# A change to a kernel

A Trainium2 kernel in raw Bass. Each change is traced through the code before it is run; then its result is given, and at the end why.

## The inputs

From the reference program:

~~~python
D_MODEL = 1024
BATCH = 1
SEQ = 256
DEPTH = 1
CHUNK = 64
ATTN_HEADS = 8
ATTN_KV_HEADS = 2
HEAD_DIM = 64
ATTN_WIDTH = ATTN_HEADS * HEAD_DIM
KV_WIDTH = ATTN_KV_HEADS * HEAD_DIM
ATTN_SCALE = HEAD_DIM ** -0.5
IDX_HEADS = 4
IDX_DIM = 64
IDX_ROPE_DIM = 32
IDX_SCALE = (IDX_HEADS ** -0.5) * (IDX_DIM ** -0.5)
IDX_TOPK_MAX = 256
QUERY_BLOCK = 128
POOL_GROUPS = 4
POOL_WINDOWS = (2, 4, 8, 16)
POOL_WIDTH = 512
POOL_GROUP_DIM = POOL_WIDTH // POOL_GROUPS
N_EXPERTS = 32
TOP_K = 4
EXPERT_DIM = D_MODEL
SWIGLU_ALPHA = 1.702
SWIGLU_LIMIT = 7.0
EXPERT_BLOCK = 256
ROPE_THETA = 10000.0
NORM_EPS = 1e-6
IN_SPLITS = (ATTN_WIDTH, KV_WIDTH, KV_WIDTH, IDX_HEADS * IDX_DIM, IDX_DIM, IDX_HEADS, POOL_WIDTH, D_MODEL, D_MODEL)
IN_WIDTH = ATTN_WIDTH + 2 * KV_WIDTH + IDX_HEADS * IDX_DIM + IDX_DIM + IDX_HEADS + POOL_WIDTH + 2 * D_MODEL
kernel_name = "hybrid_dsa_pool_moe_block"
_drawn_inputs = setup_inputs
def setup_inputs(seed: int = 0) -> dict:
    key = jax.random.key(seed)
    ks = jax.random.split(key, 24)
    L = DEPTH
    def normal(k, shape, scale):
        return jax.random.normal(k, shape, jnp.float32) * scale
    x = normal(ks[0], (BATCH, SEQ, D_MODEL), 1.0)
    offsets = jax.random.randint(ks[1], (BATCH, 1), 0, 16, dtype=jnp.int32) * CHUNK
    positions = jnp.arange(SEQ, dtype=jnp.int32)[None, :] + offsets
    return {
        "x": x,
        "positions": positions,
        "norm1_g": 1.0 + normal(ks[2], (L, D_MODEL), 0.05),
        "w_in": normal(ks[3], (L, D_MODEL, IN_WIDTH), D_MODEL ** -0.5),
        "q_norm_g": 1.0 + normal(ks[4], (L, HEAD_DIM), 0.05),
        "k_norm_g": 1.0 + normal(ks[5], (L, HEAD_DIM), 0.05),
        "idx_k_norm_g": 1.0 + normal(ks[6], (L, IDX_DIM), 0.05),
        "idx_k_norm_b": normal(ks[7], (L, IDX_DIM), 0.05),
        "w_branch_attn": normal(ks[8], (L, ATTN_WIDTH, D_MODEL), ATTN_WIDTH ** -0.5),
        "pool_mix_w": normal(ks[9], (L, POOL_GROUPS, POOL_GROUP_DIM, POOL_GROUP_DIM), POOL_GROUP_DIM ** -0.5),
        "pool_scale": 1.0 + normal(ks[10], (L, POOL_WIDTH), 0.05),
        "w_branch_pool": normal(ks[11], (L, POOL_WIDTH, D_MODEL), POOL_WIDTH ** -0.5),
        "w_out": normal(ks[12], (L, D_MODEL, D_MODEL), D_MODEL ** -0.5),
        "norm2_g": 1.0 + normal(ks[13], (L, D_MODEL), 0.05),
        "router_w": normal(ks[14], (L, D_MODEL, N_EXPERTS), D_MODEL ** -0.5),
        "router_b": normal(ks[15], (L, N_EXPERTS), 0.01),
        "w_gate_up": normal(ks[16], (L, N_EXPERTS, D_MODEL, 2 * EXPERT_DIM), D_MODEL ** -0.5),
        "b_gate_up": normal(ks[17], (L, N_EXPERTS, 2 * EXPERT_DIM), 0.02),
        "w_down": normal(ks[18], (L, N_EXPERTS, EXPERT_DIM, D_MODEL), EXPERT_DIM ** -0.5),
        "b_down": normal(ks[19], (L, N_EXPERTS, D_MODEL), 0.02),
    }
def setup_inputs(seed=0):
    import zlib
    import numpy as np
    out = dict(_drawn_inputs(seed))
    spreads = {}
    factors = {'q_norm_g': 2.762, 'b_gate_up': 5.549, 'b_down': 6.459}
    for name, (base, spread) in spreads.items():
        noise = np.random.default_rng([zlib.crc32(name.encode()), seed]).standard_normal(out[name].shape)
        drawn = base * np.exp(spread * noise) if base else spread * noise
        out[name] = __import__('jax').numpy.asarray(drawn.astype(out[name].dtype))
    for name, factor in factors.items():
        out[name] = (out[name] * factor).astype(out[name].dtype)
    return out
~~~

## The kernel

This version passes the check below. Parts that the changes do not touch are left out, as marked.

~~~python
import concourse.bass as bass
from concourse import mybir
from contextlib import ExitStack
P = 128
SEQ = 256
D = 1024
NB = SEQ // P
KC = D // P
HEADS, KV, HD = 8, 2, 64
IH, ID, IROPE = 4, 64, 32
CHUNK = 64
N_SEL = 64
GROUPS, PW = 4, 512
WINDOWS = (2, 4, 8, 16)
E, TOPK = 32, 4
T = 64
PAIRS = E // 2
BANK = 512
# ... lines 19 to 24 left out
K_IDENT, K_TRI, K_ONES, K_IOTA, K_INVF = 0, 128, 256, 384, 448
# ... lines 26 to 28 left out
P_G1, P_PS, P_G2 = 0, 8, 12
P_W = 20
GU_SLOTS, DN_SLOTS = 8, 2
SLOTS = GU_SLOTS + DN_SLOTS
HALVES = 12
PRE_UNITS = 24
UW = 4096
HW = 2048
# ... lines 37 to 48 left out
def block_kernel(nc, x_d, pos_d, w_in, w_a, w_b, w_out, mix_d, router_d, w_gu, w_dn, b_dn,
# ... lines 50 to 55 left out
    with ctx:
        def sb(name, width, dt=f32, parts=P):
            return ctx.enter_context(nc.sbuf_tensor(name, [parts, width], dt))
        def sem(name):
            return ctx.enter_context(nc.semaphore(name))
        def v3(ap, a):
            return ap.rearrange("p (a n) -> p a n", a=a)
# ... lines 63 to 67 left out
        half = [slot[s // 2][:, HW * (s % 2):HW * (s % 2) + HW] for s in range(HALVES)]
# ... lines 69 to 81 left out
        xgT_t, selb = scr[:, 4096:5120], scr[:, 5120:5376]
# ... lines 83 to 86 left out
        cols = sb("cols", P_W)
        bgu_t = sb("bgu", E * KC * 2)
        small = sb("small", 256)
        x_t = sb("x", NB * D)
        xn_t = sb("xn", NB * D)
        posi = sb("posi", NB, i32)
        n_t = sb("n_iter", 1, i32)
        rank_t = sb("rank", NB * E)
        g2_t = sb("g2", KC)
        gat_t = sb("gates", NB * E)
        ident = consts[:, K_IDENT:K_IDENT + P]
        tri = consts[:, K_TRI:K_TRI + P]
        ones = consts[:, K_ONES:K_ONES + P]
        iota = consts[:, K_IOTA:K_IOTA + T]
        invf = consts[:, K_INVF:K_INVF + 32]
        x = v3(x_t[:, :], NB)
        xn = v3(xn_t[:, :], NB)
        hT = v3(hT_t[:, :], KC)
# ... lines 105 to 127 left out
        sel = selb.rearrange("p (b e s) -> p b e s", b=NB, e=2)
        selg = [t.rearrange("p (e d s) -> p e d s", e=2, d=2) for t in selgb]
        rank, gat = v3(rank_t[:, :], NB), v3(gat_t[:, :], NB)
        bgu = bgu_t[:, :].rearrange("p (e c g) -> p e c g", e=E, c=KC)
        bd_sb, gatesT = dsb[0:E, :], selgT[0:E, 0:SEQ]
        rw = v3(selgT[:, 0:KC * E], KC)
        bank = [ctx.enter_context(nc.psum_tensor(f"bank{j}", [P, BANK], f32)) for j in range(8)]
        PAIR_BANKS = [(0, 1), (2, 3), (4, 5)]
        TB = [bank[6], bank[7]]
        GB, DB, TU, XY, SB = bank[0:2], bank[2], [bank[3], bank[6]], bank[4:6], bank[7]
        unit_in = [sem(f"unit_in{s}") for s in range(HALVES)]
        unit_used = [sem(f"unit_used{s}") for s in range(HALVES)]
        gu_in = [sem(f"gu_in{s}") for s in range(GU_SLOTS)]
# ... lines 141 to 147 stand in the diff
        dve_step = sem("dve_step")
        xn_ready = sem("xn_ready")
        t_ready = sem("t_ready")
        t_read = [sem("t_read0"), sem("t_read1")]
        job_ready, job_read = sem("job_ready"), sem("job_read")
        ms_ready, root_ready = sem("ms_ready"), sem("root_ready")
        trig_arg, trig_ready = sem("trig_arg"), sem("trig_ready")
        roped = sem("roped")
        relu_ready, relu_used = sem("relu_ready"), sem("relu_used")
        mixedT_ready = sem("mixedT_ready")
        att_masked, att_exp, prob_ready = sem("att_masked"), sem("att_exp"), sem("prob_ready")
        merged_ready, x2_ready = sem("merged_ready"), sem("x2_ready")
        lg_ready, ex_ready, gates_ready = sem("lg_ready"), sem("ex_ready"), sem("gates_ready")
        n_ready = sem("n_ready")
# ... lines 162 to 167 stand in the diff
        clipped = sem("clipped")
        sig_ready, act_ready = sem("sig_ready"), sem("act_ready")
        up_ready, prod_ready = sem("up_ready"), sem("prod_ready")
        d_done, d_copied = dn_used[1], sem("d_copied")
        JOBS = ["T0", "T1", "S", "X0", "X1", "Y0", "Y1", "Y2", "Y3"]
        done = {j: sem(f"{j}_done") for j in JOBS}
        read = {j: sem(f"{j}_read") for j in JOBS}
        groups = [(C_K, 512), (C_KI, 68), (C_Q, 512), (C_POOL, 512),
                  (C_GA, 512), (C_GA + 512, 512), (C_GP, 512), (C_GP + 512, 512)]
        def pre_unit_src(u):
            if u < 16:
                c0, n = groups[u // 2]
# ... lines 180 to 182 left out
            r = (u - r0) * 2 * P
            return w[r:r + 2 * P, :].rearrange("(k p) n -> p k n", p=P), 2 * D
        def gu_src(e, i):
            return w_gu[bass.ds(e * D + i * 2 * P, 2 * P), :].rearrange("(p k) n -> p (k n)", k=2)
        def dn_src(e, j):
# ... lines 188 to 207 stand in the diff
            def load_gu(i, e):
                sp.dma_start(gu_slot[i][:, :], gu_src(e, i % 4)).then_inc(gu_in[i], 16)
            def load_dn(j, e):
# ... lines 211 to 217 stand in the diff
                pre_unit(u)
            for j in range(DN_SLOTS):
                sp.sem_inc(dn_in[j], 16)
            for s in range(2):
                halves_used(s)
                load_gu(s, 0)
            sp.wait_ge(t_ready, TJ_O + 2)
# ... lines 225 to 228 left out
            sp.wait_ge(job_ready, 2 * (BJ_WA + NB))
# ... lines 230 to 232 left out
            sp.wait_ge(job_ready, 2 * (BJ_WB + NB))
# ... lines 234 to 239 left out
            with sp.Fori(0, n - 1) as it:
                this = sp.snap(2 * (it % PAIRS))
                after = sp.snap(2 * ((it + 1) % PAIRS))
                q = sp.snap(it + 1)
                q2 = sp.snap(2 * it + 2)
                q3 = sp.snap(2 * it + 3)
# ... lines 246 to 254 left out
                for j in range(DN_SLOTS):
                    sp.wait_ge(dn_used[j], q3)
                    load_dn(j, after)
            last = sp.snap(2 * n)
            for j in range(DN_SLOTS):
                sp.wait_ge(dn_used[j], last)
                load_dn(j, E - 1)
            credit = sp.snap(n + 1)
            for j in range(4):
                b, h = j // 2, j % 2
                sp.wait_ge(read[f"Y{j}"], credit)
                sp.dma_start(out_d[b * P:(b + 1) * P, 512 * h:512 * h + 512], x[:, b, 512 * h:512 * h + 512]).then_inc(out_done, 16)
            sp.wait_ge(out_done, 64)
        @block.gpsimd
        def _(pool_e):
            pool_e.wait_ge(unit_in[0], 16)
            pool_e.dma_start(consts[:, P:K_W], consts_d[:, P:K_W]).then_inc(small_in, 16)
            pool_e.dma_start(rows[:, :], rows_d.to_broadcast([P, R_W])).then_inc(small_in, 16)
            pool_e.dma_start(posi[:, :], pos_d).then_inc(small_in, 16)
            pool_e.wait_ge(unit_in[2], 16)
# ... lines 275 to 280 stand in the diff
            pool_e.dma_start(rw, router_d.rearrange("(k p) e -> p k e", p=P)).then_inc(rw_in, 16)
        @block.scalar
        def _(act):
            def root(col, n, which):
                act.wait_ge(ms_ready, which)
                nc.scalar.activation(small[:, col:col + n], small[:, col:col + n], ACT.Sqrt).then_inc(root_ready, 1)
            act.dma_start(ident, consts_d[:, 0:P]).then_inc(ident_in, 16)
            act.dma_start(cols[:, :], cols_d).then_inc(cols_in, 16)
            for s in (*gu_copied, act_ready, d_copied, d_copied, read["T0"], read["T1"], read["S"]):
                act.sem_inc(s, 1)
            for b in range(NB):
                act.wait_ge(x_in[b], 16)
                nc.scalar.activation(xn[:, b, :], x[:, b, :], ACT.Square, accum_out=small[:, 128 + b:129 + b]).then_inc(xn_ready, 1)
# ... lines 294 to 347 left out
            for j in range(2):
                tcopy(TJ_MIX + j, mixedT[:, 2 * j:2 * j + 2, :])
            for b in range(NB):
                tcopy(TJ_O + b, attnT[:, :, b * P:b * P + P])
# ... lines 352 to 358 stand in the diff
                act.wait_ge(xn_ready, NB + 2 * b + 1)
                nc.scalar.activation(xn[:, b, :], x[:, b, :], ACT.Copy, scale=small[:, 128 + b:129 + b]).then_inc(xn_ready, 1)
            for b in range(NB):
                act.wait_ge(lg_ready, b + 1)
                nc.scalar.activation(rr[:, 128 + 32 * b:160 + 32 * b], rr[:, 40 * b:40 * b + E], ACT.Exp,
                                     bias=small[:, 190 + b:191 + b]).then_inc(ex_ready, 1)
            act.wait_ge(gatesT_ready, NB)
            nc.scalar.activation(gatesT, SB[0:E, 0:SEQ], ACT.Copy).then_inc(gatesT_read, 1)
# ... lines 367 to 370 left out
            def sigmoid(count):
                act.wait_ge(clipped, count)
                nc.scalar.activation(sg, gu1[:, :, 0, :], ACT.Sigmoid, scale=ALPHA).then_inc(sig_ready, 1)
            def copy_d(e, count):
                act.wait_ge(d_done, count)
                nc.scalar.activation(dsb[:, 512 * e:512 * e + 512], DB[:, :], ACT.Copy).then_inc(d_copied, 1)
            def pair(q, q1, q2, q3, last):
                act.wait_ge(done["S"], q)
                nc.scalar.activation(selgT, SB[:, :], ACT.Copy).then_inc(read["S"], 1)
                copy_gu(1, q, q2)
                sigmoid(q2)
                copy_d(0, q2)
                if not last:
                    copy_gu(0, q1, q3)
                    sigmoid(q3)
                copy_d(1, q3)
# ... lines 387 to 395 left out
        def _(dve):
            steps = [0]
            def step(ins):
                steps[0] += 1
                ins.then_inc(dve_step, 1)
                dve.wait_ge(dve_step, steps[0])
# ... lines 402 to 407 left out
            def gained(j, c0, b, gain):
                dve.wait_ge(t_ready, j + 1)
                g = cols[:, gain + c0:gain + c0 + 4].unsqueeze(2).to_broadcast([P, 4, P])
                V.tensor_tensor(hT[:, c0:c0 + 4, b * P:b * P + P], v3(TB[j % 2][:, :], 4), g, ALU.mult).then_inc(t_read[j % 2], 1)
            dve.wait_ge(cols_in, 16)
            for j in range(4):
                gained(TJ_X + j, 4 * (j % 2), j // 2, P_G1)
            dve.wait_ge(xn_ready, NB)
# ... lines 416 to 422 left out
            step(V.tensor_scalar(angs[4], angs[2], MAGIC, None, ALU.add))
            step(V.tensor_scalar(angs[2], angs[4], MAGIC, None, ALU.subtract))
            for part in two_pi_parts():
                step(V.scalar_tensor_tensor(out=angs[0], in0=angs[2], scalar=-part, in1=angs[0], op0=ALU.mult, op1=ALU.add))
# ... lines 427 to 437 stand in the diff
                cb = cos[:, :, ::stride].unsqueeze(2).to_broadcast([P, NB, nh, half])
                sb_ = sin[:, :, ::stride].unsqueeze(2).to_broadcast([P, NB, nh, half])
                x1, x2 = src[:, :, :, 0:half], src[:, :, :, half:2 * half]
                t = [r[:, 0:NB * nh * half].rearrange("p (b h n) -> p b h n", b=NB, h=nh) for r in rtmp]
# ... lines 442 to 445 left out
                for o in outs:
                    V.tensor_tensor(o[:, :, :, 0:half], t[0], t[1], ALU.subtract)
                    ins = V.tensor_tensor(o[:, :, :, half:2 * half], t[2], t[3], ALU.add)
# ... lines 449 to 461 left out
            q4 = qq.rearrange("p b (h n) -> p b h n", h=HEADS)
# ... lines 463 to 494 left out
            for b in range(NB):
                nk = P * (b + 1)
                short_read(dve, (TJ_L0, TJ_L1)[b] + 2)
                step(V.tensor_scalar(score[:, b, 0:nk], relu[:, 0, 0:nk], wi3[:, b, 0:1], None, ALU.mult))
                for h in range(1, IH):
                    ins = V.scalar_tensor_tensor(out=score[:, b, 0:nk], in0=relu[:, h, 0:nk], scalar=wi3[:, b, h:h + 1],
# ... lines 501 to 513 left out
            for b in range(NB):
                nk = P * (b + 1)
# ... lines 516 to 529 left out
            for b in range(NB):
                nk = P * (b + 1)
# ... lines 532 to 547 left out
            def gated(j0, b, gate):
                j = j0 + b
                for h in range(2):
                    dve.wait_ge(job_ready, 2 * j + 1 + h)
                    V.tensor_tensor(gate[:, b, 512 * h:512 * h + 512], bank[PAIR_BANKS[j % 3][h]][:, :],
                                    gate[:, b, 512 * h:512 * h + 512], ALU.mult).then_inc(job_read, 1)
            for b in range(NB):
                gated(BJ_WA, b, siga)
            for b in range(NB):
                gated(BJ_WB, b, sigp)
                dve.wait_ge(job_read, 2 * (BJ_WB + b) + 2)
                V.tensor_tensor(siga[:, b, :], siga[:, b, :], sigp[:, b, :], ALU.add).then_inc(merged_ready, 1)
# ... lines 560 to 562 left out
            rex = v3(rr[:, 128:192], NB)
            rwork = v3(rr[:, 512:592], NB)
            msk = v3(rr[:, 640:704], NB)
            gex = v3(rr[:, 704:768], NB)
            notm = v3(rr[:, 768:832], NB)
# ... lines 568 to 583 stand in the diff
                j = TJ_R[b]
                dve.wait_ge(t_ready, j + 1)
                V.scalar_tensor_tensor(out=lgp[:, b, 0:E], in0=TB[j % 2][:, 0:E], scalar=small[:, 128 + b:129 + b],
                                       in1=rows[:, R_RB:R_RB + E], op0=ALU.mult, op1=ALU.add).then_inc(t_read[j % 2], 1)
                dve.wait_ge(t_read[j % 2], j // 2 + 1)
                step(V.max(out=tops[:, 8 * b:8 * b + 8], in_=lgp[:, b, 0:E]))
                step(V.memset(tops[:, 8 * b + TOPK:8 * b + 8], PAD))
                step(V.match_replace(out=rwork[:, b, :], in_to_replace=tops[:, 8 * b:8 * b + 8], in_values=lgp[:, b, :], imm_value=REPL))
# ... lines 592 to 619 stand in the diff
            for r in (2, 3):
                step(V.scalar_tensor_tensor(out=small[:, 223:224], in0=cnt, scalar=float(r * T), in1=small[:, 223:224], op0=ALU.is_gt, op1=ALU.add))
            V.tensor_scalar(n_t[:, :], small[:, 223:224], float(PAIRS), float(PAIRS), ALU.mult, ALU.add).then_inc(n_ready, 1)
            dve.wait_ge(n_ready, 1)
            def make_gates():
                dve.wait_ge(ex_ready, 2)
                step(V.tensor_tensor(gex, rex, msk, ALU.mult))
                step(V.tensor_reduce(out=small[:, 220:222], in_=gex, op=ALU.add, axis=AX))
                step(V.reciprocal(small[:, 220:222], small[:, 220:222]))
                V.tensor_tensor(gat, gex, small[:, 220:222].unsqueeze(2).to_broadcast([P, NB, E]), ALU.mult).then_inc(gates_ready, 1)
                dve.wait_ge(gates_ready, 1)
            def take_xgT(count):
                for h in range(2):
# ... lines 633 to 640 stand in the diff
                    g = gat[:, b, bass.ds(2 * p, 2)].unsqueeze(2).unsqueeze(2).to_broadcast([P, 2, 2, T])
                    V.tensor_tensor(selg[b], sel[:, b, :, :].unsqueeze(2).to_broadcast([P, 2, 2, T]),
                                    g, ALU.mult).then_inc(selg_ready, 1)
                rk = rank[:, :, bass.ds(2 * p, 2)]
                V.tensor_scalar(rk, rk, float(T), None, ALU.subtract).then_inc(rank_down, 1)
                dve.wait_ge(selg_ready, made2)
                dve.wait_ge(rank_down, made)
                dve.wait_ge(done["X1"], made)
# ... lines 649 to 651 left out
            def swiglu(e, expert, cnt, cnt1):
                for h in range(2):
                    dve.wait_ge(done[f"T{h}"], cnt)
                    bias = bgu[:, bass.ds(expert, 1), 4 * h:4 * h + 4, :].rearrange("p e c g -> p (e c) g")
                    V.tensor_tensor(gu1[:, 4 * h:4 * h + 4, :, :], v4(TU[h][:, :], 4, 2),
                                    bias.unsqueeze(3).to_broadcast([P, 4, 2, T]), ALU.add).then_inc(read[f"T{h}"], 1)
                for h in range(2):
                    dve.wait_ge(read[f"T{h}"], cnt1)
# ... lines 660 to 663 left out
                V.scalar_tensor_tensor(out=up1, in0=up1, scalar=1.0, in1=gu1[:, :, 0, :],
                                       op0=ALU.add, op1=ALU.mult).then_inc(prod_ready, 1)
                dve.wait_ge(prod_ready, cnt)
                dve.wait_ge(sig_ready, cnt)
                V.tensor_tensor(actT[e], up1, sg, ALU.mult).then_inc(act_ready, 1)
                dve.wait_ge(act_ready, cnt1)
            def add_to_x(count):
                for j in range(4):
                    b, h = j // 2, j % 2
                    dve.wait_ge(done[f"Y{j}"], count)
                    V.tensor_tensor(x[:, b, 512 * h:512 * h + 512], XY[h][:, :], x[:, b, 512 * h:512 * h + 512],
                                    ALU.add).then_inc(read[f"Y{j}"], 1)
            def pair(here, after, after2, q, q1, q2, q3, q4, last):
                add_to_x(q)
                copy_gu(1, q)
                if not last:
                    take_xgT(q1)
                swiglu(1, 2 * here + 1, q2, q3)
# ... lines 682 to 694 stand in the diff
            with dve.Fori(1, n - 1) as it:
                pair(dve.snap(it % PAIRS), dve.snap((it + 1) % PAIRS), dve.snap((it + 2) % PAIRS), dve.snap(it + 1),
                     dve.snap(it + 2), dve.snap(2 * it + 2), dve.snap(2 * it + 3), dve.snap(2 * it + 4), False)
            pair(PAIRS - 1, None, None, n, None, dve.snap(2 * n), dve.snap(2 * n + 1), None, True)
            add_to_x(dve.snap(n + 1))
        @block.tensor
        def _(pe):
            MM = nc.tensor.matmul
            for j in range(DN_SLOTS):
                pe.sem_inc(dn_used[j], 1)
            tj = [0]
            def t_job(j):
                assert j == tj[0], (j, tj[0])
                tj[0] += 1
                if j >= 2:
                    pe.wait_ge(t_read[j % 2], j // 2)
                return TB[j % 2]
            def transposes(j, srcs):
                dst = t_job(j)
                for k, s in enumerate(srcs):
                    ins = nc.tensor.transpose(dst[:, k * P:k * P + P], s, ident)
                ins.then_inc(t_ready, 1)
            def unit(u):
                s = u % HALVES
                pe.wait_ge(unit_in[s], 16 * (u // HALVES + 1))
                return half[s]
            def free_unit(u, ins):
                ins.then_inc(unit_used[u % HALVES], 1)
            def free_banks(j):
                if j >= 3:
                    pe.wait_ge(job_read, 2 * (j - 2))
            def projection(j, between=None):
                free_banks(j)
                n = groups[j][1]
                for half in range(2):
                    u = 2 * j + half
                    w = v3(unit(u)[:, 0:4 * n], 4)
                    for b in range(NB):
                        for k in range(4):
# ... lines 734 to 736 left out
                            if between is not None and (half, b, k) == (0, 0, 1):
                                between()
                        if between is not None and (half, b) == (0, 0):
                            short_read(pe, TJ_X + 4)
                        if half == 0 and b == 1:
# ... lines 742 to 750 stand in the diff
                for k in range(nk):
                    for at, call in between:
                        if k == at:
                            call()
                    u = u0 + k // 2
                    w = v3(unit(u)[:, :], 2)
                    for h in range(2):
                        ins = MM(bank[PAIR_BANKS[j % 3][h]][:, :], lhs[:, k, b * P:b * P + P], w[:, k % 2, 512 * h:512 * h + 512],
                                 start=k == 0, stop=k == nk - 1)
                        if k == nk - 1:
# ... lines 761 to 792 stand in the diff
            transposes(TJ_K, [kdup[:, b, kv, :] for b in range(NB) for kv in range(KV)])
            pe.wait_ge(roped, 3)
            transposes(TJ_QI, [kvqi[:, b, 256 + P * g:256 + P * g + P] for b in range(NB) for g in range(2)])
            transposes(TJ_KI, [kidup[:, b, :] for b in range(NB)])
            short_read(pe, TJ_KI + 1)
            for b in range(NB):
                nk = P * (b + 1)
                for par in range(2):
                    dst = t_job((TJ_L0, TJ_L1)[b] + par)
# ... lines 802 to 806 left out
                    ins.then_inc(t_ready, 1)
# ... lines 808 to 813 left out
            for b in range(NB):
                nk = P * (b + 1)
                per = BANK // nk
                for g in range(HEADS // per):
                    dst = t_job((TJ_S0 if b == 0 else TJ_S1) + g)
# ... lines 819 to 835 left out
            for j in range(2):
                dst = t_job(TJ_MIX + j)
# ... lines 838 to 843 left out
            for b in range(NB):
                dst = t_job(TJ_O + b)
# ... lines 846 to 852 left out
                ins.then_inc(t_ready, 1)
            for j in range(2):
                dst = t_job(TJ_POOL + j)
# ... lines 856 to 858 left out
                ins.then_inc(t_ready, 1)
            for b in range(NB):
                branch(b, BJ_WA, 16, 4, attnT)
            short_read(pe, TJ_POOL + 2)
            for b in range(NB):
                branch(b, BJ_WB, 18, 4, pooledT)
            def turn_merged(b):
# ... lines 866 to 904 stand in the diff
                        for b in range(NB):
                            ins = MM(XY[h][:, k * P:k * P + P], xn[:, b, c0:c0 + 2 * P - 1:2], selb[:, b * P:b * P + P],
                                     start=b == 0, stop=b == NB - 1)
                    ins.then_inc(done[f"X{h}"], 1)
            def gates_turned():
                pe.wait_ge(gates_ready, 1)
                for b in range(NB):
                    MM(SB[0:E, b * P:b * P + P], gat[:, b, :], ident, start=True, stop=True).then_inc(gatesT_ready, 1)
            def bias():
                pe.wait_ge(gatesT_read, 1)
                pe.wait_ge(bd_in, 16)
                for j in range(4):
                    b, h = j // 2, j % 2
                    pe.wait_ge(read[f"X{h}"] if b == 0 else read[f"Y{h}"], 1)
                    MM(XY[h][:, :], gatesT[:, b * P:b * P + P], bd_sb[:, 512 * h:512 * h + 512],
                       start=True, stop=True).then_inc(done[f"Y{j}"], 1)
            def scatter(freed, freed_by, own, turned, copied):
                pe.wait_ge(d_copied, copied)
                pe.wait_ge(read["S"], turned)
# ... lines 924 to 943 left out
            def gate_up(e, landed, copied, taken, between):
                for h in range(2):
                    pe.wait_ge(gu_copied[h], copied)
                for k in range(KC):
                    s = 4 * e + k // 2
                    if e == 0 and k % 4 == 0:
                        pe.wait_ge(read[f"X{k // 4}"], taken)
                    if k % 2 == 0:
                        pe.wait_ge(gu_in[s], landed)
                    for h in range(2):
                        for g in range(2):
                            c0 = HW * (k % 2) + D * g + 512 * h
                            ins = MM(GB[h][T * g:T * g + T, :], xgT[:, k, T * e:T * e + T],
                                     gu_slot[s][:, c0:c0 + 512], start=k == 0, stop=k == KC - 1)
                    if k % 2 == 1:
                        ins.then_inc(gu_used[s], 1)
                    for at, call in between:
                        if k == at:
                            call()
            def turn(copied, freed):
                for h in range(2):
                    pe.wait_ge(gu_copied[h], copied)
                    pe.wait_ge(read[f"T{h}"], freed)
                    for k in range(4):
                        c0 = 512 * h + k
                        ins = nc.tensor.transpose(TU[h][:, k * P:k * P + P], gu_sb[:, c0:c0 + 4 * P - 3:4], ident)
                    ins.then_inc(done[f"T{h}"], 1)
# ... lines 971 to 981 left out
            def pair(count, turn_no, y, last):
                q, q1 = count(turn_no + 0), count(turn_no + 1)
                q2, q3, q4 = count(2 * turn_no), count(2 * turn_no + 1), count(2 * turn_no + 2)
                in1, in2 = count(16 * turn_no), count(16 * turn_no + 16)
# ... lines 986 to 992 stand in the diff
                down(0, 1, dn_a, q2, q2)
                if not last:
                    gate_up(0, in2, q3, q1, ())
                down(1, 0, dn_b, q3, q3)
                if not last:
                    turn(q4, q3)
# ... lines 999 to 1008 stand in the diff
            with pe.Fori(2, n) as it:
                pair(pe.snap, it, scatter_before, False)
            pair(pe.snap, n, scatter_before, True)
            scatter(pe.snap(n + 0), "Y", pe.snap(n + 1), pe.snap(n + 1), pe.snap(2 * n + 2))
# ... lines 1013 to 1028 left out
def kernel(**inputs):
# ... lines 1030 to 1036 left out
    cols = np.concatenate([a["norm1_g"].reshape(KC, P).T, a["pool_scale"].reshape(GROUPS, P).T,
# ... lines 1038 to 1054 left out
~~~

## The check

Each version is built for the chip and then run in the instruction-level simulator with its race detector on. The run must end, and the outputs must be finite and agree with the reference within bounds. A version can fail by a data race, a semaphore race, a deadlock, NaN or inf, wrong values, a read of memory that it has not written, or a refusal by the build. The simulator fills memory that was never written with NaN and refuses most reads of bytes that still belong to an earlier tile. The race detector takes semaphore waits and drains, with what follows from them, as order. Queue order serves between TensorE's matmuls and transposes, except in the row-tile case below; on another engine it does not order a compute instruction's write after an earlier compute instruction's read, whatever the distance. It also counts as data races, when nothing orders them, two engines on one PSUM bank and 32-partition quadrant, reads included; two matmuls from different row tiles of one tiling mode into one bank and quadrant; and two Pool instructions in which different Q7 cores both read or both write the same 16 partitions, the cores being counted from each operand's start partition. A wait on an engine's compute instruction covers its earlier compute instructions. Most reads of SBUF or PSUM bytes last written under another tensor's name are refused, padding included.

## Change 1, to the kernel above

~~~diff
--- before.py
+++ after.py
@@ -141,7 +141,7 @@
         gu_used = [sem(f"gu_used{s}") for s in range(GU_SLOTS)]
         dn_in = [sem(f"dn_in{j}") for j in range(DN_SLOTS)]
         dn_used = [sem(f"dn_used{j}") for j in range(DN_SLOTS)]
-        bgu_in, turned_ready, turned_read = sem("bgu_in"), sem("turned_ready"), sem("turned_read")
+        bgu_in, g2_in, turned_ready, turned_read = sem("bgu_in"), sem("g2_in"), sem("turned_ready"), sem("turned_read")
         x_in = [sem("x_in0"), sem("x_in1")]
         ident_in, cols_in, small_in, late_in = sem("ident_in"), sem("cols_in"), sem("small_in"), sem("late_in")
         rw_in, bd_in = sem("rw_in"), sem("bd_in")
@@ -162,6 +162,7 @@
         chosen_ready = sem("chosen_ready")
         gatesT_ready, gatesT_read = sem("gatesT_ready"), sem("gatesT_read")
         out_done = sem("out_done")
+        count_ready, count_read = sem("count_ready"), sem("count_read")
         sel_ready, selg_ready, rank_down = sem("sel_ready"), sem("selg_ready"), sem("rank_down")
         gu_done = [gu_used[3], gu_used[7]]
         gu_copied = [sem(f"gu_copied{h}") for h in range(2)]
@@ -188,20 +189,27 @@
             return w_dn[bass.ds(e * D + j * 4 * P, 4 * P), :].rearrange("(p k) n -> p (k n)", k=4)
         (TJ_X, TJ_K, TJ_QI, TJ_KI, TJ_L0, TJ_L1, TJ_Q, TJ_MIX, TJ_POOL, TJ_S0, TJ_S1,
          TJ_P0, TJ_P1, TJ_O, TJ_M, TJ_H2, TJ_R, TJ_RANK) = (
-            0, 4, 5, 6, 7, 9, 11, 25, 29, 13, 15, 19, 21, 27, 31, (35, 39), (37, 41), (38, 42))
+            0, 4, 5, 6, 7, 9, 11, 25, 29, 13, 15, 19, 21, 27, 31, ((35, 36), (38, 41)), (37, 40), (39, 42))
         BJ_WA, BJ_WB, BJ_WO = 8, 10, 12
         def short_read(eng, n):
             eng.wait_ge(t_read[0], (n + 1) // 2)
             eng.wait_ge(t_read[1], n // 2)
-        PRE_TURNS = PRE_UNITS // HALVES
+        LAST_OF_BRANCH = {17: 2 * (BJ_WA + NB), 19: 2 * (BJ_WB + NB), 23: 2 * (BJ_WO + NB)}
         block = ctx.enter_context(nc.Block())
         @block.sync
         def _(sp):
             sp.dma_start(x[:, 0, :], x_d[0:P, :]).then_inc(x_in[0], 16)
+            def unit_free(u):
+                if u < 16 and u % 2 == 1:
+                    sp.wait_ge(job_ready, u + 1)
+                elif u in LAST_OF_BRANCH:
+                    sp.wait_ge(job_ready, LAST_OF_BRANCH[u])
+                else:
+                    sp.wait_ge(unit_used[u % HALVES], u // HALVES + 1 if u % 2 == 0 else 1)
             def pre_unit(u):
                 s = u % HALVES
                 if u >= HALVES:
-                    sp.wait_ge(unit_used[s], u // HALVES)
+                    unit_free(u - HALVES)
                 src, w = pre_unit_src(u)
                 k = 4 if u < 16 else 2
                 sp.dma_start(v3(half[s][:, 0:w], k), src).then_inc(unit_in[s], 16)
@@ -211,7 +219,7 @@
                 sp.dma_start(dn_slot[j][:, :], dn_src(e, j)).then_inc(dn_in[j], 16)
             def halves_used(s):
                 for u in (2 * s, 2 * s + 1):
-                    sp.wait_ge(unit_used[u], PRE_TURNS)
+                    unit_free(HALVES + u)
             pre_unit(0)
             sp.dma_start(x[:, 1, :], x_d[P:2 * P, :]).then_inc(x_in[1], 16)
             for u in range(1, PRE_UNITS):
@@ -275,6 +283,10 @@
             pool_e.dma_start(bands_t, bands_d).then_inc(late_in, 16)
             pool_e.dma_start(mixw, mix_d.rearrange("g c d -> c g d")).then_inc(late_in, 16)
             pool_e.dma_start(bgu_t[:, :], bgu_d).then_inc(bgu_in, 16)
+            for k in range(2):
+                for m in range(2):
+                    pool_e.dma_start(g2_t[64 * m:64 * m + 64, k:KC:2],
+                                     cols_d[k:P:2, P_G2 + m:P_G2 + KC:2], allow_slow_non_contiguous=True).then_inc(g2_in, 16)
             pool_e.wait_ge(t_ready, TJ_M + 4)
             pool_e.dma_start(bd_sb, b_dn).then_inc(bd_in, 16)
             pool_e.wait_ge(merged_ready, NB)
@@ -352,7 +364,7 @@
             for j in (0, 2):
                 tcopy(TJ_M + j, hT[:, 0:4, (j // 2) * P:(j // 2) * P + P])
             for b in range(NB):
-                act.wait_ge(x2_ready, b + 1)
+                act.wait_ge(x2_ready, 2 * b + 2)
                 nc.scalar.activation(xn[:, b, :], x[:, b, :], ACT.Square, accum_out=small[:, 128 + b:129 + b]).then_inc(xn_ready, 1)
                 root(128 + b, 1, 4 + b)
                 act.wait_ge(root_ready, 10 + 2 * b - 2)
@@ -427,11 +439,6 @@
             V.tensor_scalar(angs[1], angs[0], 3.1415925, -3.1415925, ALU.min, ALU.max).then_inc(trig_arg, 1)
             step(V.scalar_tensor_tensor(out=angs[4], in0=angs[0], scalar=-1.0, in1=angs[0], op0=ALU.mult, op1=ALU.max))
             V.tensor_scalar(angs[3], angs[4], -1.0, TWO_PI / 4, ALU.mult, ALU.add).then_inc(trig_arg, 1)
-            dve.wait_ge(turned_ready, 1)
-            V.tensor_copy(bgu_t[:, :].rearrange("p (e j k g) -> p e j k g", e=E, j=2, k=4),
-                          bank[4][:, :].rearrange("p (k e j g) -> p e j k g", k=4, e=E, j=2)).then_inc(turned_read, 1)
-            V.tensor_copy(g2_t[:, :].rearrange("p (j k) -> p j k", k=2), bank[5][:, 0:KC].rearrange("p (k j) -> p j k", k=2)).then_inc(turned_read, 1)
-            dve.wait_ge(turned_read, 2)
             cos = v3(cos_t, NB)
             sin = v3(sin_t, NB)
             def rope(src, outs, nh, half, stride):
@@ -568,16 +575,13 @@
             first_cnt, first_off = rr[:, 832:864], rr[:, 864:896]
             tops = small[:, 204:220]
             iota4 = iota.unsqueeze(1).unsqueeze(1).to_broadcast([P, NB, 2, T])
-            def residual(b):
+            def residual(b, h):
                 j = BJ_WO + b
-                for h in range(2):
-                    dve.wait_ge(job_ready, 2 * j + 1 + h)
-                    V.tensor_tensor(x[:, b, 512 * h:512 * h + 512], bank[PAIR_BANKS[j % 3][h]][:, :],
-                                    x[:, b, 512 * h:512 * h + 512], ALU.add).then_inc(job_read, 1)
-                dve.wait_ge(job_read, 2 * j + 2)
+                dve.wait_ge(job_ready, 2 * j + 1 + h)
+                V.tensor_tensor(x[:, b, 512 * h:512 * h + 512], bank[PAIR_BANKS[j % 3][h]][:, :],
+                                x[:, b, 512 * h:512 * h + 512], ALU.add).then_inc(job_read, 1)
+                dve.wait_ge(job_read, 2 * j + 1 + h)
                 dve.sem_inc(x2_ready, 1)
-                for g in range(2):
-                    gained(TJ_H2[b] + g, 4 * g, b, P_G2)
             def choose(b):
                 dve.wait_ge(xn_ready, NB + 2 * b + 1)
                 root_and_reciprocal(128 + b, 1, 1.0 / D, 4 + b)
@@ -592,28 +596,40 @@
                 V.tensor_scalar(msk[:, b, :], rwork[:, b, 0:E], -3.395e38, None, ALU.is_lt).then_inc(chosen_ready, 1)
                 V.tensor_scalar(small[:, 190 + b:191 + b], tops[:, 8 * b:8 * b + 1], -1.0, None, ALU.mult).then_inc(lg_ready, 1)
                 dve.wait_ge(chosen_ready, b + 1)
-            residual(0)
+            residual(0, 0)
+            residual(0, 1)
+            for g in range(2):
+                gained(TJ_H2[0][g], 4 * g, 0, P_G2)
             step(V.memset(lgp[:, :, E:E + 8], PAD))
             choose(0)
             step(V.tensor_scalar(notm[:, 0, :], msk[:, 0, :], -BIG_RANK, BIG_RANK, ALU.mult, ALU.add))
+            residual(1, 0)
+            gained(TJ_H2[1][0], 0, 0, P_G2)
             j = TJ_RANK[0]
             dve.wait_ge(t_ready, j + 1)
-            V.tensor_tensor(rank[:, 0, :], TB[j % 2][:, 0:E], notm[:, 0, :], ALU.add)
+            step(V.tensor_tensor(rank[:, 0, :], TB[j % 2][:, 0:E], notm[:, 0, :], ALU.add))
             V.tensor_copy(first_cnt, TB[j % 2][:, P:P + E])
             V.tensor_scalar(first_off, TB[j % 2][:, P:P + E], BIG_RANK, None, ALU.add).then_inc(t_read[j % 2], 1)
             dve.wait_ge(t_read[j % 2], j // 2 + 1)
-            residual(1)
+            def first_sel(b):
+                r = rank[:, b, 0:2].unsqueeze(2).to_broadcast([P, 2, T])
+                V.tensor_tensor(sel[:, b, :, :], iota.unsqueeze(1).to_broadcast([P, 2, T]), r, ALU.is_equal).then_inc(sel_ready, 1)
+            first_sel(0)
+            residual(1, 1)
+            gained(TJ_H2[1][1], 4, 0, P_G2)
             choose(1)
             step(V.scalar_tensor_tensor(out=notm[:, 1, :], in0=msk[:, 1, :], scalar=-BIG_RANK, in1=first_off, op0=ALU.mult, op1=ALU.add))
             j = TJ_RANK[1]
             dve.wait_ge(t_ready, j + 1)
-            step(V.tensor_tensor(rank[:, 1, :], TB[j % 2][:, 0:E], notm[:, 1, :], ALU.add))
+            V.tensor_tensor(rank[:, 1, :], TB[j % 2][:, 0:E], notm[:, 1, :], ALU.add).then_inc(t_read[j % 2], 1)
+            dve.wait_ge(t_read[j % 2], j // 2 + 1)
+            first_sel(1)
             def make_sel(p):
                 r = rank[:, :, bass.ds(2 * p, 2)].unsqueeze(3).to_broadcast([P, NB, 2, T])
                 V.tensor_tensor(sel, iota4, r, ALU.is_equal).then_inc(sel_ready, 1)
-            make_sel(0)
-            V.tensor_tensor(first_cnt, TB[j % 2][:, P:P + E], first_cnt, ALU.add).then_inc(t_read[j % 2], 1)
-            dve.wait_ge(t_read[j % 2], j // 2 + 1)
+            dve.wait_ge(count_ready, 1)
+            V.tensor_tensor(first_cnt, TU[0][:, 0:E], first_cnt, ALU.add).then_inc(count_read, 1)
+            dve.wait_ge(count_read, 1)
             cnt = small[:, 222:223]
             step(V.tensor_reduce(out=cnt, in_=first_cnt, op=ALU.max, axis=AX))
             step(V.tensor_scalar(small[:, 223:224], cnt, float(T), None, ALU.is_gt))
@@ -633,8 +649,8 @@
                     dve.wait_ge(done[f"X{h}"], count)
                     g = g2_t[:, 4 * h:4 * h + 4].unsqueeze(2).to_broadcast([P, 4, P])
                     V.tensor_tensor(xgT[:, 4 * h:4 * h + 4, :], v3(XY[h][:, :], 4), g, ALU.mult).then_inc(read[f"X{h}"], 1)
-            def scale_gates(p, made, made2, turned):
-                dve.wait_ge(sel_ready, made)
+            def scale_gates(p, sels, made, made2, turned):
+                dve.wait_ge(sel_ready, sels)
                 if turned is not None:
                     dve.wait_ge(done["S"], turned)
                 for b in range(NB):
@@ -682,13 +698,18 @@
                 if not last:
                     copy_gu(0, q1)
                     swiglu(0, 2 * after, q3, q4)
-                    scale_gates(after, q1, q4, q)
+                    scale_gates(after, q2, q1, q4, q)
                     make_sel(after2)
+            dve.wait_ge(g2_in, 64)
             take_xgT(1)
             make_gates()
-            scale_gates(0, 1, 2, None)
+            scale_gates(0, 2, 1, 2, None)
             make_sel(1)
             copy_gu(0, 1)
+            dve.wait_ge(turned_ready, 1)
+            V.tensor_copy(bgu_t[:, :].rearrange("p (e j k g) -> p e j k g", e=E, j=2, k=4),
+                          DB[:, :].rearrange("p (k e j g) -> p e j k g", k=4, e=E, j=2)).then_inc(turned_read, 1)
+            dve.wait_ge(turned_read, 1)
             swiglu(0, 0, 1, 2)
             pair(0, 1, 2, 1, 2, 2, 3, 4, False)
             n = dve.value_load(n_t[0:1, 0:1], min_val=PAIRS, max_val=4 * PAIRS)
@@ -742,9 +763,6 @@
                             free_unit(u, ins)
                         if half == 1:
                             ins.then_inc(job_ready, 1)
-                    if half == 1:
-                        pe.wait_ge(job_ready, 2 * j + 2)
-                        pe.sem_inc(unit_used[u % HALVES], 1)
             def branch(b, j0, u0, nk, lhs, between=()):
                 j = j0 + b
                 free_banks(j)
@@ -761,32 +779,22 @@
                             ins.then_inc(job_ready, 1)
                     if b == NB - 1 and k % 2 == 1 and k < nk - 1:
                         free_unit(u, ins)
-                if b == NB - 1:
-                    pe.wait_ge(job_ready, 2 * (j0 + NB))
-                    pe.sem_inc(unit_used[(u0 + nk // 2 - 1) % HALVES], 1)
             pe.wait_ge(ident_in, 16)
             def turn_x(b):
                 pe.wait_ge(x_in[b], 16)
                 for g in range(2):
                     transposes(TJ_X + 2 * b + g, [x[:, b, (4 * g + k) * P:(4 * g + k + 1) * P] for k in range(4)])
-            def turn_tables():
+            def turn_biases():
                 pe.wait_ge(bgu_in, 16)
-                pe.wait_ge(cols_in, 16)
                 for k in range(4):
                     for g in range(4):
-                        MM(bank[4][32 * g:32 * g + 32, k * P:k * P + P], ident[:, k::4],
-                           bgu_t[:, :].rearrange("p (e j c g) -> p e j c g", e=E, j=2, c=4)[:, :, :, g, :],
-                           start=True, stop=True)
-                for k in range(2):
-                    for g in range(2):
-                        ins = MM(bank[5][64 * g:64 * g + 64, 4 * k:4 * k + 4], ident[:, k::2], cols[:, P_G2 + g:P_G2 + g + 7:2],
+                        ins = MM(DB[32 * g:32 * g + 32, k * P:k * P + P], ident[:, k::4],
+                                 bgu_t[:, :].rearrange("p (e j c g) -> p e j c g", e=E, j=2, c=4)[:, :, :, g, :],
                                  start=True, stop=True)
                 ins.then_inc(turned_ready, 1)
-                pe.wait_ge(turned_read, 2)
             turn_x(0)
             short_read(pe, TJ_X + 2)
             projection(0, lambda: turn_x(1))
-            turn_tables()
             for j in range(1, 4):
                 projection(j)
             pe.wait_ge(roped, 1)
@@ -866,39 +874,77 @@
                 pe.wait_ge(merged_ready, b + 1)
                 for g in range(2):
                     transposes(TJ_M + 2 * b + g, [siga[:, b, (4 * g + k) * P:(4 * g + k + 1) * P] for k in range(4)])
-            def turn_x2(b):
-                pe.wait_ge(x2_ready, b + 1)
-                for g in range(2):
-                    transposes(TJ_H2[b] + g, [x[:, b, (4 * g + k) * P:(4 * g + k + 1) * P] for k in range(4)])
+            def turn_x2(b, halves):
+                for g in halves:
+                    pe.wait_ge(x2_ready, 2 * b + g + 1)
+                    transposes(TJ_H2[b][g], [x[:, b, (4 * g + k) * P:(4 * g + k + 1) * P] for k in range(4)])
             turn_merged(0)
             short_read(pe, TJ_M + 2)
             msk = v3(rr[:, 640:704], NB)
-            def router(b):
+            router_out = []
+            def router(b, halves):
                 pe.wait_ge(rw_in, 16)
-                dst = t_job(TJ_R[b])
-                short_read(pe, TJ_H2[b] + 2)
-                for k in range(KC):
-                    ins = MM(dst[:, 0:E], hT[:, k, b * P:b * P + P], rw[:, k, :], start=k == 0, stop=k == KC - 1)
-                ins.then_inc(t_ready, 1)
+                for g in halves:
+                    if g == 0:
+                        router_out.append(t_job(TJ_R[b]))
+                    short_read(pe, TJ_H2[b][g] + 1)
+                    for k in range(4 * g, 4 * g + 4):
+                        ins = MM(router_out[b][:, 0:E], hT[:, k, 0:P], rw[:, k, :], start=k == 0, stop=k == KC - 1)
+                if g == 1:
+                    ins.then_inc(t_ready, 1)
             def ranks(b):
                 pe.wait_ge(chosen_ready, b + 1)
                 dst = t_job(TJ_RANK[b])
-                MM(dst[:, 0:E], tri, msk[:, b, :], start=True, stop=True)
-                MM(dst[:, P:P + E], ones, msk[:, b, :], start=True, stop=True).then_inc(t_ready, 1)
+                if b == 0:
+                    MM(dst[:, 0:E], tri, msk[:, b, :], start=True, stop=True)
+                    MM(dst[:, P:P + E], ones, msk[:, b, :], start=True, stop=True).then_inc(t_ready, 1)
+                else:
+                    MM(dst[:, 0:E], tri, msk[:, b, :], start=True, stop=True).then_inc(t_ready, 1)
+                    MM(TU[0][:, 0:E], ones, msk[:, b, :], start=True, stop=True).then_inc(count_ready, 1)
+            def gather_first(h):
+                pe.wait_ge(sel_ready, 1)
+                pe.wait_ge(xn_ready, 2 * NB)
+                for k in range(4):
+                    c0 = (4 * h + k) // 2 * 2 * P + k % 2
+                    MM(XY[h][:, k * P:k * P + P], xn[:, 0, c0:c0 + 2 * P - 1:2], selb[:, 0:P], start=k == 0, stop=False)
+            def gather_rest():
+                pe.wait_ge(sel_ready, 2)
+                pe.wait_ge(xn_ready, 3 * NB)
+                for h in range(2):
+                    for k in range(4):
+                        c0 = (4 * h + k) // 2 * 2 * P + k % 2
+                        ins = MM(XY[h][:, k * P:k * P + P], xn[:, 1, c0:c0 + 2 * P - 1:2], selb[:, P:2 * P], start=False, stop=k == 3)
+                    ins.then_inc(done[f"X{h}"], 1)
             branch(0, BJ_WO, 20, 8, hT, ((4, lambda: turn_merged(1)),))
             short_read(pe, TJ_M + 4)
-            branch(1, BJ_WO, 20, 8, hT, ((2, lambda: turn_x2(0)), (4, lambda: router(0))))
-            ranks(0)
-            turn_x2(1)
-            router(1)
+            free_banks(BJ_WO + 1)
+            for h in range(2):
+                for k in range(KC):
+                    if h == 0 and k == 4:
+                        turn_x2(0, (0, 1))
+                    if h == 1 and k == 0:
+                        router(0, (0, 1))
+                    if h == 1 and k == 3:
+                        turn_x2(1, (0,))
+                    if h == 1 and k == 6:
+                        ranks(0)
+                    u = 20 + k // 2
+                    ins = MM(bank[PAIR_BANKS[(BJ_WO + 1) % 3][h]][:, :], hT[:, k, P:2 * P],
+                             v3(unit(u)[:, :], 2)[:, k % 2, 512 * h:512 * h + 512], start=k == 0, stop=k == KC - 1)
+                    if k == KC - 1:
+                        ins.then_inc(job_ready, 1)
+                    elif h == 1 and k % 2 == 1:
+                        free_unit(u, ins)
+            router(1, (0,))
+            turn_x2(1, (1,))
+            gather_first(0)
+            router(1, (1,))
+            gather_first(1)
             ranks(1)
-            pe.wait_ge(job_read, 2 * (BJ_WO + NB))
-            pe.wait_ge(xn_ready, 3 * NB)
             def gather(count, freed):
                 pe.wait_ge(sel_ready, count)
-                if freed is not None:
-                    for h in range(2):
-                        pe.wait_ge(read[f"Y{2 + h}"], freed)
+                for h in range(2):
+                    pe.wait_ge(read[f"Y{2 + h}"], freed)
                 for h in range(2):
                     for k in range(4):
                         c0 = (4 * h + k) // 2 * 2 * P + k % 2
@@ -986,7 +1032,7 @@
                 dn_a, dn_b = count(32 * turn_no), count(32 * turn_no + 16)
                 between = [(1, lambda: y(q, q2)), (3, lambda: gates_by_slot(q, q2))]
                 if not last:
-                    between.append((5, lambda: gather(q1, q)))
+                    between.append((5, lambda: gather(count(turn_no + 2), q)))
                 gate_up(1, in1, q2, None, between)
                 down(0, 0, dn_a, q2, q2)
                 turn(q3, q2)
@@ -999,10 +1045,12 @@
                 down(1, 1, dn_b, q3, q3)
             def scatter_before(q, q2):
                 scatter(q, "X", q, q, q2)
-            gather(1, None)
-            gate_up(0, 16, 1, 1, [(2, gates_turned)])
+            gather_rest()
+            gate_up(0, 16, 1, 1, [(3, gates_turned), (5, turn_biases)])
             short_read(pe, TJ_RANK[1] + 1)
+            pe.wait_ge(count_read, 1)
             turn(2, 1)
+            pe.wait_ge(turned_read, 1)
             pair(int, 1, lambda q, q2: bias(), False)
             pe.wait_ge(n_ready, 1)
             n = pe.value_load(n_t[0:1, 0:1], min_val=PAIRS, max_val=4 * PAIRS)
~~~

### Trace

1. Hunks in the order of the diff.
 - Semaphore `g2_in` is added.
 - `count_ready` and `count_read` are added.
 - Transposition job numbers change: `TJ_H2` = ((35,36),(38,41)), `TJ_R` = (37,40), `TJ_RANK` = (39,42). `PRE_TURNS` goes and `LAST_OF_BRANCH` comes.
 - SP: `unit_free` waits on `job_ready` or `unit_used` before half slots are reloaded, and `halves_used` uses it.
 - Pool queue: four strided DMAs fill `g2_t`.
 - ACT: the second norm waits `x2_ready` at 2b+2.
 - DVE: the table copies out of banks 4 and 5 go.
 - DVE: `residual(b, h)` works by halves. `gained` for row block 1 now writes `hT[..., 0:P]`. `first_sel` builds the selection per block, and the count comes from `TU[0]` (bank 3).
 - DVE: `scale_gates` takes a separate `sels` count, and the bias table is copied from `DB` (bank 2).
 - PE: the `sem_inc` on `unit_used` goes. `turn_biases` uses bank 2. `turn_x2` and `router` work by halves. `gather_first` and `gather_rest` split the first gather over banks 4 and 5. The last branch is written out by hand.

2. SP reload counts.
 - For odd u below 16 the wait is `job_ready` at u+1. Projection j adds two, so u=1 needs 2 and u=15 needs 16, both reached.
 - Units 17, 19 and 23 need 20, 24 and 28, which are the ends of jobs 9, 11 and 13.
 - Unit 21 sits in half 9, whose first user, unit 9, is released through `job_ready`. A `unit_used` count of 1 is therefore its own release.
 - Units 16, 18, 20 and 22 need 2, after the even first-turn unit has added 1. The hand-written branch calls `free_unit` for 20, 21 and 22 at `h == 1 and k % 2 == 1`, and unit 23 is covered by `job_ready` 28.

 The removed `sem_inc` calls lose no wait.

3. `g2_t` contents. The old path gave partition 64g+i, column 2j+k the value `cols[2i+k, P_G2+g+2j]`. The DMA with m=g reads `cols_d[k:P:2, P_G2+m:...:2]`, a 64 by 4 block, into `g2_t[64m:64m+64, k:KC:2]`. The values are the same. The first reader, `take_xgT`, is preceded by `dve.wait_ge(g2_in, 64)`, and four DMAs of 16 make 64.

4. Bank 4/5 accumulation. Does `gather_first` with `start=k == 0, stop=False` lose groups? The Trainium skill's PSUM page says a `first_mm` matmul clears the bits of the whole bank over the quadrants it writes, and that later flagless matmuls overwrite where the bit is clear. So k=0 clears, k=1..3 overwrite other columns, and `gather_rest` adds. Job 11 was the last to use banks 4 and 5 (11 % 3 = 2). DVE's read of it precedes `merged_ready`, long before `sel_ready`. The sums hold.

5. `hT[..., 0:P]` reused for block 1. `gained(TJ_H2[1][0], 0, 0, P_G2)` overwrites what `router(0)` reads. It waits for `t_ready` 39, given by transposes that PE issues after `router(0)`. A wait covers earlier PE work, so no race arises.

6. Job order against the assert in `t_job`. PE opens 33 and 34 in `turn_merged(1)`, then 35 and 36 at h=0 k=4, 37 at h=1 k=0, 38 at k=3 and 39 at k=6. After the loop it opens 40 (`router(1, (0,))`), 41 (`turn_x2(1, (1,))`) and 42 (`ranks(1)`). The opening order is right. Completion differs for one job: 40 is opened in the first half of `router(1)`, but its `ins.then_inc(t_ready, 1)` stands under `if g == 1:`, so it comes after job 41 has completed.

7. Do the waits allow that inversion? The counters up to this point:
 - Jobs 0 to 39 are complete, so `t_ready` is 40.
 - DVE has read even jobs up to 38, so `t_read[0]` is 20. It has read odd jobs up to 39, so `t_read[1]` is 20.
 - ACT's list of initial `sem_inc` calls names `gu_copied`, `act_ready`, `d_copied` and `read["T0"]`, `read["T1"]` and `read["S"]`. It gives `t_ready` and `t_read` no extra credit.

 PE runs `router(1, (0,))`. `t_job(40)` needs `t_read[0]` 20, and `short_read(39)` needs 20 and 19, so both pass. `turn_x2(1, (1,))` needs `x2_ready` 4, which DVE gives in `residual(1, 1)` once `job_ready` is 28. `t_job(41)` needs `t_read[1]` 20, which passes. The transposes raise `t_ready` to 41.

 `gather_first(0)` needs `sel_ready` 1 and `xn_ready` 4, and both arrive from block 0.

8. Next on PE is `router(1, (1,))`. It calls `short_read(pe, TJ_H2[b][g] + 1)` with 41 + 1 = 42, that is `t_read[0] >= 43 // 2 = 21` and `t_read[1] >= 21`.
 - The 21st increment of `t_read[0]` is the read of even job 40, this router's own result. DVE makes it in `choose(1)`.
 - The 21st increment of `t_read[1]` is the read of job 41, in `gained(TJ_H2[1][1], 4, 0, P_G2)`.

 DVE, after `residual(1, 1)`, stands in that `gained` at `dve.wait_ge(t_ready, j + 1)` with j = 41, so it needs 42. Only 41 increments exist. The 42nd is on the last matmul of `router(1)`, behind the PE wait.

 So PE waits for DVE's reads, and DVE waits for PE's increment.

9. Could another engine break the cycle? Only transposition jobs raise `t_ready`, one each, as every `j + 1` wait in the passing code requires. The lines left out come earlier in PE's order and fill jobs below 31, whose counts those same waits fix. Even if `t_ready` were 42, PE would still need job 40 read before finishing job 40. `choose(1)` also comes after the blocked `gained` in DVE's order. Nothing frees either side.

10. Remaining places, briefly.
 - `ranks(1)` writes bank 3 after `chosen_ready` 2, which follows DVE's last read of bank 3 in `residual(1, 1)`.
 - `turn(2, 1)` waits `count_read` before transposing into `TU[0]`.
 - `turn_biases` writes bank 2, last read in `residual(1, 0)`, and `turned_read` comes before `pair`.
 - `sels` counts 2 first, then q2 = 3 for the selection made by `make_sel(1)`, which agrees with `sel_ready`.

 Earlier use of `selb`'s bytes in `scr` lies in lines left out, so it stays open.

11. Weighing. Steps 2 to 6 and 10 show no race on the printed lines before the blocked point. Steps 7 to 9 give a cycle that holds on every schedule: PE in the second half of `router(1)` waits for `t_read` 21/21, while DVE waits for `t_ready` 42 with 41 given. The run is expected to stop there, with ACT and SP idle behind it. The forecast is deadlock.

Verdict before the run: it deadlocks (chance of passing: 3 in 100).

### Result

The version deadlocked.

~~~text
DeadlockException: Deadlock detected!
simulate(): machine quiescent with 9 timeline(s) still parked — deadlock:
  Core 0: DVE waits for PE, PE waits for DVE.
  The program has branches, so an instruction said to be still to come may never run.
  Core 0: DVE is stuck at I-829 (TensorTensor, kernel.py:423): t_ready (Sem158) is 41 and must be >= 42. PE I-1651 (Matmult, kernel.py:892) would add 1, but comes 4 instructions after I-1647, where PE is stuck; 1 more instruction would add to it.
  Core 0: PE is stuck at I-1647 (EventSemaphore, just before kernel.py:892): t_read0 (Sem159) is 20 and must be >= 21. DVE I-836 (TensorScalarPtr, kernel.py:590) would add 1, but comes 4 instructions after I-829, where DVE is stuck; 1 more instruction would add to it.
  Core 0: SP is stuck at I-119 (TensorLoad, kernel.py:247): n_ready (Sem179) is 0 and must be >= 1. DVE I-864 (TensorScalarPtr, kernel.py:638) would add 1, but comes 19 instructions after I-829, where DVE is stuck.
  Core 0: ACT is stuck at I-406 (Activation, kernel.py:298): ms_ready (Sem163) is 4 and must be >= 5. DVE I-831 (TensorScalarPtr, kernel.py:416) would add 1, but comes 1 instruction after I-829, where DVE is stuck.
  Core 0: PL is stuck at I-2293 (EventSemaphore, just after kernel.py:293): barrier_Pool_Activation_PE_DVE_SP_gather (Sem96) is 0 and must be >= 4. SP 
~~~

## Trying a fix

Steps 7 to 9 found it: DVE I-829 needs `t_ready` 42 with 41 given, and PE I-1647 needs `t_read0` 21 with 20. Job 41 completes before job 40, so counts must follow completion. Separately, step 10 misreads `q2`: it is 2t, but `sel_ready` holds t+2.

~~~diff
--- before.py
+++ after.py
@@ -418,6 +418,6 @@
                 V.reciprocal(small[:, col:col + n], small[:, col:col + n]).then_inc(root_ready, 1)
                 dve.wait_ge(root_ready, 2 * which)
-            def gained(j, c0, b, gain):
-                dve.wait_ge(t_ready, j + 1)
+            def gained(j, c0, b, gain, ahead=1):
+                dve.wait_ge(t_ready, j + ahead)
                 g = cols[:, gain + c0:gain + c0 + 4].unsqueeze(2).to_broadcast([P, 4, P])
                 V.tensor_tensor(hT[:, c0:c0 + 4, b * P:b * P + P], v3(TB[j % 2][:, :], 4), g, ALU.mult).then_inc(t_read[j % 2], 1)
@@ -587,5 +587,5 @@
                 root_and_reciprocal(128 + b, 1, 1.0 / D, 4 + b)
                 j = TJ_R[b]
-                dve.wait_ge(t_ready, j + 1)
+                dve.wait_ge(t_ready, j + 1 + b)
                 V.scalar_tensor_tensor(out=lgp[:, b, 0:E], in0=TB[j % 2][:, 0:E], scalar=small[:, 128 + b:129 + b],
                                        in1=rows[:, R_RB:R_RB + E], op0=ALU.mult, op1=ALU.add).then_inc(t_read[j % 2], 1)
@@ -617,5 +617,5 @@
             first_sel(0)
             residual(1, 1)
-            gained(TJ_H2[1][1], 4, 0, P_G2)
+            gained(TJ_H2[1][1], 4, 0, P_G2, 0)
             choose(1)
             step(V.scalar_tensor_tensor(out=notm[:, 1, :], in0=msk[:, 1, :], scalar=-BIG_RANK, in1=first_off, op0=ALU.mult, op1=ALU.add))
@@ -690,5 +690,5 @@
                     V.tensor_tensor(x[:, b, 512 * h:512 * h + 512], XY[h][:, :], x[:, b, 512 * h:512 * h + 512],
                                     ALU.add).then_inc(read[f"Y{j}"], 1)
-            def pair(here, after, after2, q, q1, q2, q3, q4, last):
+            def pair(here, after, after2, q, q1, q2, q3, q4, sels, last):
                 add_to_x(q)
                 copy_gu(1, q)
@@ -699,5 +699,5 @@
                     copy_gu(0, q1)
                     swiglu(0, 2 * after, q3, q4)
-                    scale_gates(after, q2, q1, q4, q)
+                    scale_gates(after, sels, q1, q4, q)
                     make_sel(after2)
             dve.wait_ge(g2_in, 64)
@@ -712,10 +712,11 @@
             dve.wait_ge(turned_read, 1)
             swiglu(0, 0, 1, 2)
-            pair(0, 1, 2, 1, 2, 2, 3, 4, False)
+            pair(0, 1, 2, 1, 2, 2, 3, 4, 3, False)
             n = dve.value_load(n_t[0:1, 0:1], min_val=PAIRS, max_val=4 * PAIRS)
             with dve.Fori(1, n - 1) as it:
                 pair(dve.snap(it % PAIRS), dve.snap((it + 1) % PAIRS), dve.snap((it + 2) % PAIRS), dve.snap(it + 1),
-                     dve.snap(it + 2), dve.snap(2 * it + 2), dve.snap(2 * it + 3), dve.snap(2 * it + 4), False)
-            pair(PAIRS - 1, None, None, n, None, dve.snap(2 * n), dve.snap(2 * n + 1), None, True)
+                     dve.snap(it + 2), dve.snap(2 * it + 2), dve.snap(2 * it + 3), dve.snap(2 * it + 4),
+                     dve.snap(it + 3), False)
+            pair(PAIRS - 1, None, None, n, None, dve.snap(2 * n), dve.snap(2 * n + 1), None, None, True)
             add_to_x(dve.snap(n + 1))
         @block.tensor
@@ -888,5 +889,6 @@
                     if g == 0:
                         router_out.append(t_job(TJ_R[b]))
-                    short_read(pe, TJ_H2[b][g] + 1)
+                    j = TJ_H2[b][g]
+                    pe.wait_ge(t_read[j % 2], j // 2 + 1)
                     for k in range(4 * g, 4 * g + 4):
                         ins = MM(router_out[b][:, 0:E], hT[:, k, 0:P], rw[:, k, :], start=k == 0, stop=k == KC - 1)
~~~

DVE now takes job 41 at `t_ready` 41 and job 40 at 42, and the router waits only for the read of its own `hT` half, so the cycle opens. In the pair loop `sels` is t+2: 3, 4, 5, where `q2` gave 2, 4, 6 and would block the third turn. The risks are one more snapped value on DVE and the earlier use of `selb`'s bytes in left-out lines. A pass is likely. Chance of passing: 82 in 100.

The patched version passed the check.

The pass bears out both counts. The patch cures the fault and keeps the split router and the order of PE's jobs, in which job 41 gives the 41st increment of `t_ready` and job 40 the 42nd; DVE's waits now follow that order instead of `j + 1`. The `sels` lines were not run alone, so their need rests on the count, not on a run. The patched version was not run on a chip.

## Why change 1 failed

The deciding rule comes from the code: a wait for `t_ready` at `j + 1` counts completions, so it fits job j only while jobs finish in number order. In the passing kernel the router ran whole, after both transposes, so opening and finishing orders agreed.

The `sel_ready` count has its own rule: it must grow by one a turn, as `make_sel` does. Before the change, `q1` did so.

A chip would hang too: the Trainium skill's page on debugging hangs lists unsatisfiable semaphore waits as a cause.

The trace in hindsight. The forecast was right, and steps 6 to 8 decided it.

Step 10 is false in one item: "then q2 = 3 for the selection made by `make_sel(1)`". `pair(0, 1, 2, 1, 2, 2, 3, 4, False)` passes q2 = 2, while that selection is the third `sel_ready` increment. In the loop q2 is `2 * it + 2`: 4 at it = 1, which matches, but 6 at it = 2, when only 5 increments exist. By that count DVE would hang there as well, a second fault missed. No run showed it: the first stopped earlier, and the patched version has it mended.

Two smaller slips change no count. Step 7 credits every earlier read to DVE, but `tcopy(TJ_MIX + j, ...)` and `tcopy(TJ_O + b, ...)` stand in ACT's block. Step 9 says that the lines left out come earlier in PE's order, but lines 924 to 943 and 971 to 981 stand after the blocked point.

Step 10 left the earlier use of `selb`'s bytes open, in lines left out; the patched version passed with that use as it is. Step 9 leans on the passing code's counts for jobs below 31, and the failing run's message confirms the total at the blocked point.

To carry over. When a job on a shared completion counter is split so that another job runs between its halves, check that jobs finish in the order of their numbers, or that each wait counts the order in which they finish, and that no wait before a job's increment needs that job's own read.
